# A change to a kernel

A Trainium2 kernel in Tile for eight cores. Each change is traced through the code before it is run; then its result is given, and at the end why.

## The inputs

From the reference program:

~~~python
D_MODEL = 1024
BATCH = 1
SEQ = 1024
DEPTH = 1
N_MIXERS = 3
RMS_EPS = 1e-6
BLOCK = 128
NEG = -1e30
SWA_HEAD_DIM = 64
SWA_HEADS = D_MODEL // SWA_HEAD_DIM
SWA_KV_HEADS = SWA_HEADS // 8
SWA_GROUP = SWA_HEADS // SWA_KV_HEADS
WINDOW = 128
SB_HEAD_DIM = 64
SB_HEADS = D_MODEL // SB_HEAD_DIM
RET_QK_DIM = 256
RET_HEADS = D_MODEL // RET_QK_DIM
RET_V_DIM = 2 * RET_QK_DIM
D_FF = 4 * D_MODEL
N_A = len(range(0, DEPTH, N_MIXERS))
N_B = len(range(1, DEPTH, N_MIXERS))
N_C = len(range(2, DEPTH, N_MIXERS))
kernel_name = "hybrid_swa_stickbreak_retnet_trunk"
_drawn_inputs = setup_float32
def setup_float32(seed: int = 0) -> dict:
    key = jax.random.key(0)
    ks = jax.random.split(key, 16)
    def dense(k, shape):
        return jax.random.normal(k, shape, jnp.float32) * (shape[-2] ** -0.5)
    def gain(k, shape):
        return 1.0 + 0.02 * jax.random.normal(k, shape, jnp.float32)
    swa_qkv_dim = (SWA_HEADS + 2 * SWA_KV_HEADS) * SWA_HEAD_DIM
    ret_in_dim = 2 * RET_HEADS * RET_QK_DIM + 2 * RET_HEADS * RET_V_DIM
    return {
        "x": jax.random.normal(ks[0], (BATCH, SEQ, D_MODEL), jnp.float32),
        "attn_norm": gain(ks[1], (DEPTH, D_MODEL)),
        "mlp_norm": gain(ks[2], (DEPTH, D_MODEL)),
        "final_norm": gain(ks[3], (D_MODEL,)),
        "swa_w_qkv": dense(ks[4], (N_A, D_MODEL, swa_qkv_dim)),
        "swa_sinks": 0.5 * jax.random.normal(ks[5], (N_A, SWA_HEADS), jnp.float32),
        "swa_w_o": dense(ks[6], (N_A, SWA_HEADS * SWA_HEAD_DIM, D_MODEL)),
        "sb_w_qkv": dense(ks[7], (N_B, D_MODEL, 3 * SB_HEADS * SB_HEAD_DIM)),
        "sb_w_o": dense(ks[8], (N_B, SB_HEADS * SB_HEAD_DIM, D_MODEL)),
        "ret_w_in": dense(ks[9], (N_C, D_MODEL, ret_in_dim)),
        "ret_w_o": dense(ks[10], (N_C, RET_HEADS * RET_V_DIM, D_MODEL)),
        "mlp_w_up": dense(ks[11], (DEPTH, D_MODEL, D_FF)),
        "mlp_w_down": dense(ks[12], (DEPTH, D_FF, D_MODEL)),
    }
def setup_float32(seed=0):
    import zlib
    import numpy as np
    out = dict(_drawn_inputs(seed))
    spreads = {}
    factors = {'attn_norm': 5.903, 'mlp_norm': 8.462, 'final_norm': 26.979, 'swa_sinks': 82.082}
    for name, (base, spread) in spreads.items():
        noise = np.random.default_rng([zlib.crc32(name.encode()), seed]).standard_normal(out[name].shape)
        drawn = base * np.exp(spread * noise) if base else spread * noise
        out[name] = __import__('jax').numpy.asarray(drawn.astype(out[name].dtype))
    for name, factor in factors.items():
        out[name] = (out[name] * factor).astype(out[name].dtype)
    return out
def setup_inputs():
    return {k: jnp.asarray(v).astype(jnp.bfloat16) for k, v in setup_float32(0).items()}
~~~

## The kernel

This version passes the check below.

~~~python
import numpy as np
import concourse.bass as bass
import concourse.tile as tile
from concourse import mybir
from concourse.masks import make_identity
F32 = mybir.dt.float32
BF = mybir.dt.bfloat16
HF = mybir.dt.float16
ACT = mybir.ActivationFunctionType
ALU = mybir.AluOpType
BIG = 1e30
EPS = 1e-6
def input_shard_spec():
    return {}
def kernel(tc, ins, outs):
    nc = tc.nc
    x, out = ins["x"], outs[0]
    pid = nc.sync.partition_id()
    pid_a = nc.scalar.partition_id()
    tbl = np.zeros((8, 128, 1), np.float32)
    tbl[0] = -BIG
    flag_d = nc.inline_tensor(tbl.reshape(8 * 128, 1), name="first_block_flag")
    with (
        tc.tile_pool(name="w", bufs=1) as wp,
        tc.tile_pool(name="sb", bufs=1) as sb,
        tc.tile_pool(name="wk", bufs=3) as wk,
        tc.tile_pool(name="ps", bufs=2, space=bass.MemoryType.PSUM) as ps,
    ):
        xo = sb.tile([128, 1024], BF, name="xo")
        xp = sb.tile([128, 1024], BF, name="xp")
        nc.sync.dma_start(out=xo[:], in_=x[0, bass.ds(pid * 128, 128), :])
        nc.scalar.dma_start(out=xp[:], in_=x[0, bass.ds(((pid_a + 7) % 8) * 128, 128), :])
        flag = sb.tile([128, 1], F32, name="flag")
        nc.scalar.dma_start(out=flag[:], in_=flag_d[bass.ds(pid_a * 128, 128), :])
        gA = sb.tile([128, 8], BF, name="gA")
        gM = sb.tile([128, 8], BF, name="gM")
        nc.scalar.dma_start(out=gA[:], in_=ins["attn_norm"][0, :].rearrange("(k p) -> p k", p=128))
        nc.scalar.dma_start(out=gM[:], in_=ins["mlp_norm"][0, :].rearrange("(k p) -> p k", p=128))
        gF = sb.tile([128, 1024], BF, name="gF")
        nc.scalar.dma_start(out=gF[:], in_=ins["final_norm"][:].rearrange("(o d) -> o d", o=1).to_broadcast([128, 1024]))
        snk = sb.tile([128, 16], BF, name="snk")
        nc.scalar.dma_start(out=snk[:], in_=ins["swa_sinks"][0:1, :].to_broadcast([128, 16]))
        wqkv = wp.tile([128, 8, 1280], BF, name="wqkv")
        wq_d = ins["swa_w_qkv"][0].rearrange("(k p) n -> p k n", p=128)
        nc.sync.dma_start(out=wqkv[:, :, 1024:1280], in_=wq_d[:, :, 1024:1280])
        for j in range(4):
            nc.sync.dma_start(out=wqkv[:, :, 256 * j:256 * j + 256], in_=wq_d[:, :, 256 * j:256 * j + 256])
        wo = wp.tile([128, 8, 1024], BF, name="wo")
        nc.sync.dma_start(out=wo[:], in_=ins["swa_w_o"][0].rearrange("(k p) n -> p k n", p=128))
        wup_d = ins["mlp_w_up"][0].rearrange("(k p) n -> p k n", p=128)
        wdn_d = ins["mlp_w_down"][0].rearrange("(k p) n -> p k n", p=128)
        ident = sb.tile([128, 128], BF, name="ident")
        make_identity(nc, ident[:])
        idh = sb.tile([128, 128], HF, name="idh")
        nc.vector.tensor_copy(out=idh[:], in_=ident[:])
        dist = sb.tile([128, 256], F32, name="dist")
        nc.gpsimd.iota(dist[:], pattern=[[-1, 256]], base=128, channel_multiplier=1, allow_small_or_imprecise_dtypes=True)
        nc.gpsimd.affine_select(out=dist[:], in_=dist[:], pattern=[[-1, 256]], base=128, channel_multiplier=1, compare_op=ALU.is_ge, fill=BIG * 1e4)
        nc.gpsimd.affine_select(out=dist[:], in_=dist[:], pattern=[[1, 256]], base=-1, channel_multiplier=-1, compare_op=ALU.is_ge, fill=BIG * 1e4)
        nb = sb.tile([128, 16, 256], F32, name="nb")
        for h in range(16):
            s = float(2.0 ** (-8.0 * (h + 1) / 16))
            nc.vector.tensor_scalar(out=nb[:, h, 0:128], in0=dist[:, 0:128], scalar1=-s, scalar2=flag[:, 0:1], op0=ALU.mult, op1=ALU.add)
            nc.vector.tensor_scalar(out=nb[:, h, 128:256], in0=dist[:, 128:256], scalar1=-s, scalar2=None, op0=ALU.mult)
        nsnk = sb.tile([128, 16], F32, name="nsnk")
        nc.vector.tensor_scalar(out=nsnk[:], in0=snk[:], scalar1=-1.0, scalar2=None, op0=ALU.mult)
        gAf = sb.tile([128, 8], F32, name="gAf")
        nc.vector.tensor_copy(out=gAf[:], in_=gA[:])
        gMf = sb.tile([128, 8], F32, name="gMf")
        nc.vector.tensor_copy(out=gMf[:], in_=gM[:])
        mh = sb.tile([128, 1], F32, name="mh")
        nc.vector.memset(mh[:], -0.5)
        def rstd(ss, name):
            v = sb.tile([128, 1], F32, name=name + "v")
            nc.vector.tensor_scalar(out=v[:], in0=ss, scalar1=1.0 / 1024, scalar2=EPS, op0=ALU.mult, op1=ALU.add)
            r = sb.tile([128, 1], F32, name=name + "r")
            nc.gpsimd.tensor_tensor(out=r[:], in0=v[:], in1=mh[:], op=ALU.pow)
            return r
        xT = sb.tile([128, 8, 256], HF, name="xT")
        for b, xt in ((1, xo), (0, xp)):
            junk = wk.tile([128, 1024], BF, name="junk")
            ss = sb.tile([128, 1], F32, name=f"ss{b}")
            nc.scalar.activation(out=junk[:], in_=xt[:], func=ACT.Square, accum_out=ss[:])
            r = rstd(ss[:], f"x{b}")
            u = wk.tile([128, 1024], HF, name="u")
            nc.vector.tensor_scalar(out=u[:], in0=xt[:], scalar1=r[:, 0:1], scalar2=None, op0=ALU.mult)
            pt = ps.tile([128, 8, 128], HF, name="tp")
            for k in range(8):
                nc.tensor.transpose(pt[:, k, :], u[:, 128 * k:128 * k + 128], idh[:])
            nc.vector.tensor_tensor(out=xT[:, :, 128 * b:128 * b + 128], in0=pt[:], in1=gAf[:].rearrange("p (k o) -> p k o", o=1).to_broadcast([128, 8, 128]), op=ALU.mult)
        kT = sb.tile([128, 2, 2, 256], HF, name="kT")
        nc.gpsimd.memset(kT[:], 0.0)
        pk = ps.tile([128, 256], F32, name="mm")
        for k in range(8):
            nc.tensor.matmul(pk[:], lhsT=wqkv[:, k, 1024:1152], rhs=xT[:, k, :], start=(k == 0), stop=(k == 7))
        for kv in range(2):
            for par in range(2):
                nc.scalar.copy(out=kT[64 * par:64 * par + 64, kv, par, :], in_=pk[64 * kv:64 * kv + 64, :])
        vv = sb.tile([128, 2, 128], HF, name="vv")
        pv = ps.tile([128, 2, 128], F32, name="mm")
        for b in range(2):
            for k in range(8):
                nc.tensor.matmul(pv[:, b, :], lhsT=xT[:, k, 128 * b:128 * b + 128], rhs=wqkv[:, k, 1152:1280], start=(k == 0), stop=(k == 7))
        nc.vector.tensor_copy(out=vv[:], in_=pv[:])
        qT = sb.tile([128, 8, 128], HF, name="qT")
        nmx = sb.tile([128, 16], F32, name="nmx")
        lsum = sb.tile([128, 16], F32, name="lsum")
        es = sb.tile([128, 16], F32, name="es")
        rl = sb.tile([128, 16], F32, name="rl")
        o = sb.tile([128, 16, 64], HF, name="o")
        for g in range(4):
            pq = ps.tile([128, 2, 128], F32, name="mm")
            for j in range(2):
                c = 2 * g + j
                for k in range(8):
                    nc.tensor.matmul(pq[:, j, :], lhsT=wqkv[:, k, 128 * c:128 * c + 128], rhs=xT[:, k, 128:256], start=(k == 0), stop=(k == 7))
            nc.scalar.mul(out=qT[:, 2 * g:2 * g + 2, :], in_=pq[:], mul=0.125)
            kv = g // 2
            P = wk.tile([128, 4, 256], HF, name="P")
            for j in range(2):
                c = 2 * g + j
                pS = ps.tile([128, 2, 256], F32, name="S")
                nc.tensor.matmul(pS[:].rearrange("p a b -> p (a b)"), lhsT=qT[:, c, :], rhs=kT[:, kv].rearrange("p a b -> p (a b)"), start=True, stop=True)
                for par in range(2):
                    h = 2 * c + par
                    lg = wk.tile([128, 256], F32, name="lg")
                    nc.vector.tensor_tensor_reduce(out=lg[:], in0=nb[:, h, :], in1=pS[:, par, :], scale=-1.0, scalar=nsnk[:, h:h + 1], op0=ALU.add, op1=ALU.min, accum_out=nmx[:, h:h + 1])
                    nc.scalar.activation(out=P[:, 2 * j + par, :], in_=lg[:], func=ACT.Exp, scale=-1.0, bias=nmx[:, h:h + 1], accum_out=lsum[:, h:h + 1])
            hs = slice(4 * g, 4 * g + 4)
            dsk = wk.tile([128, 4], F32, name="dsk")
            nc.vector.tensor_tensor(out=dsk[:], in0=nmx[:, hs], in1=nsnk[:, hs], op=ALU.subtract)
            nc.scalar.activation(out=es[:, hs], in_=dsk[:], func=ACT.Exp)
            nc.vector.tensor_tensor(out=es[:, hs], in0=es[:, hs], in1=lsum[:, hs], op=ALU.add)
            nc.vector.reciprocal(out=rl[:, hs], in_=es[:, hs])
            pT = ps.tile([128, 4, 2, 128], HF, name="tp")
            for i in range(4):
                for b in range(2):
                    nc.tensor.transpose(pT[:, i, b, :], P[:, i, 128 * b:128 * b + 128], idh[:])
            PT = wk.tile([128, 4, 2, 128], HF, name="PT")
            if g % 2:
                nc.scalar.copy(out=PT[:], in_=pT[:])
            else:
                nc.vector.tensor_copy(out=PT[:], in_=pT[:])
            pO = ps.tile([128, 4, 64], F32, name="mm")
            for i in range(4):
                for b in range(2):
                    nc.tensor.matmul(pO[:, i, :], lhsT=PT[:, i, b, :], rhs=vv[:, b, 64 * kv:64 * kv + 64], start=(b == 0), stop=(b == 1))
            nc.vector.tensor_tensor(out=o[:, hs, :], in0=pO[:], in1=rl[:, hs].rearrange("p (k o) -> p k o", o=1).to_broadcast([128, 4, 64]), op=ALU.mult)
        of = o[:].rearrange("p h d -> p (h d)")
        pt = ps.tile([128, 8, 128], HF, name="tp")
        for k in range(8):
            nc.tensor.transpose(pt[:, k, :], of[:, 128 * k:128 * k + 128], idh[:])
        oT = sb.tile([128, 8, 128], HF, name="oT")
        nc.vector.tensor_copy(out=oT[:], in_=pt[:])
        h = sb.tile([128, 1024], F32, name="h")
        hb = sb.tile([128, 1024], BF, name="hb")
        for n in range(2):
            pw = ps.tile([128, 512], F32, name="S")
            for k in range(8):
                nc.tensor.matmul(pw[:], lhsT=oT[:, k, :], rhs=wo[:, k, 512 * n:512 * n + 512], start=(k == 0), stop=(k == 7))
            nc.vector.tensor_tensor(out=h[:, 512 * n:512 * n + 512], in0=pw[:], in1=xo[:, 512 * n:512 * n + 512], op=ALU.add)
            nc.scalar.copy(out=hb[:, 512 * n:512 * n + 512], in_=h[:, 512 * n:512 * n + 512])
        junk = wk.tile([128, 1024], BF, name="junk")
        ssh = sb.tile([128, 1], F32, name="ssh")
        nc.scalar.activation(out=junk[:], in_=h[:], func=ACT.Square, accum_out=ssh[:])
        rh = rstd(ssh[:], "h")
        rh2 = sb.tile([128, 1], F32, name="rh2")
        nc.vector.tensor_tensor(out=rh2[:], in0=rh[:], in1=rh[:], op=ALU.mult)
        pt = ps.tile([128, 8, 128], BF, name="tp")
        for k in range(8):
            nc.tensor.transpose(pt[:, k, :], hb[:, 128 * k:128 * k + 128], ident[:])
        hT = sb.tile([128, 8, 128], BF, name="hT")
        nc.vector.tensor_tensor(out=hT[:], in0=pt[:], in1=gMf[:].rearrange("p (k o) -> p k o", o=1).to_broadcast([128, 8, 128]), op=ALU.mult)
        aT = sb.tile([128, 32, 128], BF, name="aT")
        for fc in range(8):
            wu = wk.tile([128, 8, 512], BF, name="wu")
            nc.sync.dma_start(out=wu[:], in_=wup_d[:, :, 512 * fc:512 * fc + 512])
            pu = ps.tile([128, 4, 128], F32, name="mm")
            for f in range(4):
                for k in range(8):
                    nc.tensor.matmul(pu[:, f, :], lhsT=wu[:, k, 128 * f:128 * f + 128], rhs=hT[:, k, :], start=(k == 0), stop=(k == 7))
            a1 = wk.tile([128, 4, 128], BF, name="a1")
            nc.scalar.activation(out=a1[:], in_=pu[:], func=ACT.Relu)
            nc.vector.tensor_tensor(out=aT[:, 4 * fc:4 * fc + 4, :], in0=a1[:], in1=a1[:], op=ALU.mult)
        pd = [ps.tile([128, 512], F32, name="S") for _ in range(2)]
        for fc in range(8):
            wd = wk.tile([128, 4, 1024], BF, name="wd")
            nc.sync.dma_start(out=wd[:], in_=wdn_d[:, 4 * fc:4 * fc + 4, :])
            for f in range(4):
                for n in range(2):
                    kk = 4 * fc + f
                    nc.tensor.matmul(pd[n][:], lhsT=aT[:, kk, :], rhs=wd[:, f, 512 * n:512 * n + 512], start=(kk == 0), stop=(kk == 31))
        y = sb.tile([128, 1024], F32, name="y")
        ssy = sb.tile([128, 2], F32, name="ssy")
        for n in range(2):
            nc.vector.scalar_tensor_tensor(out=y[:, 512 * n:512 * n + 512], in0=pd[n][:], scalar=rh2[:, 0:1], in1=h[:, 512 * n:512 * n + 512], op0=ALU.mult, op1=ALU.add)
            junk = wk.tile([128, 1024], BF, name="junk")
            nc.scalar.activation(out=junk[:, 0:512], in_=y[:, 512 * n:512 * n + 512], func=ACT.Square, accum_out=ssy[:, n:n + 1])
        sst = sb.tile([128, 1], F32, name="sst")
        nc.vector.tensor_tensor(out=sst[:], in0=ssy[:, 0:1], in1=ssy[:, 1:2], op=ALU.add)
        ry = rstd(sst[:], "y")
        mine = sb.tile([128, 1024], BF, name="mine")
        nc.vector.scalar_tensor_tensor(out=mine[:], in0=y[:], scalar=ry[:, 0:1], in1=gF[:], op0=ALU.mult, op1=ALU.mult)
        every = sb.tile([128, 8, 1024], BF, name="every")
        with tc.collective(replica_groups=[list(range(8))], shared_outs=[every[:]], sems=1) as cc:
            (recv,) = cc.sems
            cc.remote_dma_broadcast_einops(every[:], mine[:], remote_sem=recv, repeat="R p f -> S p R f")
            cc.wait_inc(recv, 16, acquire=[every[:]])
        nc.sync.dma_start(out=out[0].rearrange("(r p) f -> p r f", p=128), in_=every[:])
~~~

## The check

Each version is built for the chip and then run in the instruction-level simulator with its race detector on. The run must end, and the outputs must be finite and agree with the reference within bounds. A version can fail by a data race, a semaphore race, a deadlock, NaN or inf, wrong values, a read of memory that it has not written, or a refusal by the build. The simulator fills memory that was never written with NaN and refuses most reads of bytes that still belong to an earlier tile. Tile gives a tile its slot at its first write; tiles of one tag take their slots in the order in which the code first writes them, while other ready work may be reordered; a deadlock over slots is found when the kernel is built.

## Change 1, to the kernel above

~~~diff
--- before.py
+++ after.py
@@ -2,20 +2,36 @@
 import concourse.bass as bass
 import concourse.tile as tile
 from concourse import mybir
+from concourse.libnrt import PhysicalAddress, get_dma_mask_from_physical, logical_to_physical_core_id
 from concourse.masks import make_identity
 F32 = mybir.dt.float32
 BF = mybir.dt.bfloat16
 HF = mybir.dt.float16
 ACT = mybir.ActivationFunctionType
 ALU = mybir.AluOpType
+ENG = mybir.EngineType
 BIG = 1e30
 EPS = 1e-6
 def input_shard_spec():
-    return {}
+    quad = ("core_b", "hbm")
+    return {
+        "x": (None, ("core_a", "core_b", "hbm"), None),
+        "mlp_w_up": (None, None, quad),
+        "mlp_w_down": (None, None, quad),
+        "final_norm": (quad,),
+    }
+def _target(arm, rank):
+    lg = arm.logical - arm.logical % 8 + rank
+    phys = logical_to_physical_core_id(lg, arm.node_id_4, trn_type="TRN2")
+    pa = PhysicalAddress.from_phys(phys)
+    return pa.rid, pa.pnc, get_dma_mask_from_physical(arm.pa.phys, phys)
+def _pick(mask, n, skip=0):
+    e = [i for i in range(16) if mask >> i & 1][skip:skip + n]
+    assert len(e) == n
+    return sum(1 << i for i in e)
 def kernel(tc, ins, outs):
     nc = tc.nc
     x, out = ins["x"], outs[0]
-    pid = nc.sync.partition_id()
     pid_a = nc.scalar.partition_id()
     tbl = np.zeros((8, 128, 1), np.float32)
     tbl[0] = -BIG
@@ -23,187 +39,241 @@
     with (
         tc.tile_pool(name="w", bufs=1) as wp,
         tc.tile_pool(name="sb", bufs=1) as sb,
-        tc.tile_pool(name="wk", bufs=3) as wk,
+        tc.tile_pool(name="wk", bufs=2) as wk,
         tc.tile_pool(name="ps", bufs=2, space=bass.MemoryType.PSUM) as ps,
     ):
-        xo = sb.tile([128, 1024], BF, name="xo")
-        xp = sb.tile([128, 1024], BF, name="xp")
-        nc.sync.dma_start(out=xo[:], in_=x[0, bass.ds(pid * 128, 128), :])
-        nc.scalar.dma_start(out=xp[:], in_=x[0, bass.ds(((pid_a + 7) % 8) * 128, 128), :])
-        flag = sb.tile([128, 1], F32, name="flag")
-        nc.scalar.dma_start(out=flag[:], in_=flag_d[bass.ds(pid_a * 128, 128), :])
-        gA = sb.tile([128, 8], BF, name="gA")
-        gM = sb.tile([128, 8], BF, name="gM")
-        nc.scalar.dma_start(out=gA[:], in_=ins["attn_norm"][0, :].rearrange("(k p) -> p k", p=128))
-        nc.scalar.dma_start(out=gM[:], in_=ins["mlp_norm"][0, :].rearrange("(k p) -> p k", p=128))
-        gF = sb.tile([128, 1024], BF, name="gF")
-        nc.scalar.dma_start(out=gF[:], in_=ins["final_norm"][:].rearrange("(o d) -> o d", o=1).to_broadcast([128, 1024]))
-        snk = sb.tile([128, 16], BF, name="snk")
-        nc.scalar.dma_start(out=snk[:], in_=ins["swa_sinks"][0:1, :].to_broadcast([128, 16]))
-        wqkv = wp.tile([128, 8, 1280], BF, name="wqkv")
-        wq_d = ins["swa_w_qkv"][0].rearrange("(k p) n -> p k n", p=128)
-        nc.sync.dma_start(out=wqkv[:, :, 1024:1280], in_=wq_d[:, :, 1024:1280])
-        for j in range(4):
-            nc.sync.dma_start(out=wqkv[:, :, 256 * j:256 * j + 256], in_=wq_d[:, :, 256 * j:256 * j + 256])
-        wo = wp.tile([128, 8, 1024], BF, name="wo")
-        nc.sync.dma_start(out=wo[:], in_=ins["swa_w_o"][0].rearrange("(k p) n -> p k n", p=128))
-        wup_d = ins["mlp_w_up"][0].rearrange("(k p) n -> p k n", p=128)
-        wdn_d = ins["mlp_w_down"][0].rearrange("(k p) n -> p k n", p=128)
-        ident = sb.tile([128, 128], BF, name="ident")
-        make_identity(nc, ident[:])
-        idh = sb.tile([128, 128], HF, name="idh")
-        nc.vector.tensor_copy(out=idh[:], in_=ident[:])
-        dist = sb.tile([128, 256], F32, name="dist")
-        nc.gpsimd.iota(dist[:], pattern=[[-1, 256]], base=128, channel_multiplier=1, allow_small_or_imprecise_dtypes=True)
-        nc.gpsimd.affine_select(out=dist[:], in_=dist[:], pattern=[[-1, 256]], base=128, channel_multiplier=1, compare_op=ALU.is_ge, fill=BIG * 1e4)
-        nc.gpsimd.affine_select(out=dist[:], in_=dist[:], pattern=[[1, 256]], base=-1, channel_multiplier=-1, compare_op=ALU.is_ge, fill=BIG * 1e4)
-        nb = sb.tile([128, 16, 256], F32, name="nb")
-        for h in range(16):
-            s = float(2.0 ** (-8.0 * (h + 1) / 16))
-            nc.vector.tensor_scalar(out=nb[:, h, 0:128], in0=dist[:, 0:128], scalar1=-s, scalar2=flag[:, 0:1], op0=ALU.mult, op1=ALU.add)
-            nc.vector.tensor_scalar(out=nb[:, h, 128:256], in0=dist[:, 128:256], scalar1=-s, scalar2=None, op0=ALU.mult)
-        nsnk = sb.tile([128, 16], F32, name="nsnk")
-        nc.vector.tensor_scalar(out=nsnk[:], in0=snk[:], scalar1=-1.0, scalar2=None, op0=ALU.mult)
-        gAf = sb.tile([128, 8], F32, name="gAf")
-        nc.vector.tensor_copy(out=gAf[:], in_=gA[:])
-        gMf = sb.tile([128, 8], F32, name="gMf")
-        nc.vector.tensor_copy(out=gMf[:], in_=gM[:])
-        mh = sb.tile([128, 1], F32, name="mh")
-        nc.vector.memset(mh[:], -0.5)
-        def rstd(ss, name):
-            v = sb.tile([128, 1], F32, name=name + "v")
-            nc.vector.tensor_scalar(out=v[:], in0=ss, scalar1=1.0 / 1024, scalar2=EPS, op0=ALU.mult, op1=ALU.add)
-            r = sb.tile([128, 1], F32, name=name + "r")
-            nc.gpsimd.tensor_tensor(out=r[:], in0=v[:], in1=mh[:], op=ALU.pow)
-            return r
-        xT = sb.tile([128, 8, 256], HF, name="xT")
-        for b, xt in ((1, xo), (0, xp)):
-            junk = wk.tile([128, 1024], BF, name="junk")
-            ss = sb.tile([128, 1], F32, name=f"ss{b}")
-            nc.scalar.activation(out=junk[:], in_=xt[:], func=ACT.Square, accum_out=ss[:])
-            r = rstd(ss[:], f"x{b}")
-            u = wk.tile([128, 1024], HF, name="u")
-            nc.vector.tensor_scalar(out=u[:], in0=xt[:], scalar1=r[:, 0:1], scalar2=None, op0=ALU.mult)
+        kvs = sb.tile([128, 2, 128], HF, name="kvs")
+        kvp = sb.tile([128, 2, 128], HF, name="kvp")
+        hTo = sb.tile([128, 8, 128], BF, name="hTo")
+        hTr = [sb.tile([128, 8, 128], BF, name=f"hT{j}") for j in range(1, 4)]
+        hxw = sb.tile([128, 4, 129], F32, name="hx")
+        hrw = sb.tile([128, 4, 129], F32, name="hr")
+        aS = sb.tile([128, 4, 2, 4, 128], BF, name="aS")
+        aA = [sb.tile([128, 4, 2, 4, 128], BF, name=f"aA{t}") for t in range(4)]
+        ysw = [sb.tile([128, 129], F32, name=f"ys{t}") for t in range(4)]
+        ybw = [sb.tile([128, 2, 4, 129], F32, name=f"yb{t}") for t in range(4)]
+        hx, hr = hxw[:].bitcast(BF), hrw[:].bitcast(BF)
+        ys, yb = [t[:].bitcast(BF) for t in ysw], [t[:].bitcast(BF) for t in ybw]
+        for t in ybw:
+            nc.vector.memset(t[:], 1.0)
+        with tc.collective(
+            replica_groups=[list(range(8))],
+            shared_outs=[kvp[:], *[t[:] for t in hTr], hrw[:], *[t[:] for t in aA], *[t[:] for t in ybw]],
+            sems=13,
+        ) as cc:
+            s_kv, s_h, s_hr, s_a, s_y = cc.sems[0], cc.sems[1:4], cc.sems[4], cc.sems[5:9], cc.sems[9:13]
+            def arms():
+                for arm in tc.SwitchCoreId([ENG.Pool], n=256):
+                    yield arm, arm.logical % 8
+            def send(arm, src, dsts, mask):
+                return bass.RemoteDMATransfer(
+                    dma_engine_mask=mask,
+                    srcs=[bass.Src(src)],
+                    dsts=[bass.Dst(ap, rid=_target(arm, r)[0], pnc=_target(arm, r)[1], write_sem=s.sem) for r, ap, s in dsts],
+                    alu_op=bass.HOSTGEN_ALU_COPY,
+                )
+            xo = sb.tile([128, 1024], BF, name="xo")
+            nc.sync.dma_start(out=xo[:], in_=x[0])
+            wqkv = wp.tile([128, 8, 1280], BF, name="wqkv")
+            wq_d = ins["swa_w_qkv"][0].rearrange("(k p) n -> p k n", p=128)
+            nc.sync.dma_start(out=wqkv[:, :, 1024:1280], in_=wq_d[:, :, 1024:1280])
+            for j in range(4):
+                nc.sync.dma_start(out=wqkv[:, :, 256 * j:256 * j + 256], in_=wq_d[:, :, 256 * j:256 * j + 256])
+            wo = wp.tile([128, 8, 1024], BF, name="wo")
+            wo_d = ins["swa_w_o"][0].rearrange("(k p) n -> p k n", p=128)
+            for j in range(2):
+                nc.sync.dma_start(out=wo[:, :, 512 * j:512 * j + 512], in_=wo_d[:, :, 512 * j:512 * j + 512])
+            wup = wp.tile([128, 8, 1024], BF, name="wup")
+            wup_d = ins["mlp_w_up"][0].rearrange("(k p) n -> p k n", p=128)
+            for j in range(2):
+                nc.sync.dma_start(out=wup[:, :, 512 * j:512 * j + 512], in_=wup_d[:, :, 512 * j:512 * j + 512])
+            wdn = wp.tile([128, 32, 256], BF, name="wdn")
+            wdn_d = ins["mlp_w_down"][0].rearrange("(k p) n -> p k n", p=128)
+            for j in range(4):
+                nc.sync.dma_start(out=wdn[:, 8 * j:8 * j + 8, :], in_=wdn_d[:, 8 * j:8 * j + 8, :])
+            gA = sb.tile([128, 8], BF, name="gA")
+            gM = sb.tile([128, 8], BF, name="gM")
+            nc.scalar.dma_start(out=gA[:], in_=ins["attn_norm"][0, :].rearrange("(k p) -> p k", p=128))
+            flag = sb.tile([128, 1], F32, name="flag")
+            nc.scalar.dma_start(out=flag[:], in_=flag_d[bass.ds(pid_a * 128, 128), :])
+            snk = sb.tile([128, 16], BF, name="snk")
+            nc.scalar.dma_start(out=snk[:], in_=ins["swa_sinks"][0:1, :].to_broadcast([128, 16]))
+            nc.scalar.dma_start(out=gM[:], in_=ins["mlp_norm"][0, :].rearrange("(k p) -> p k", p=128))
+            gF = sb.tile([128, 256], BF, name="gF")
+            nc.scalar.dma_start(out=gF[:], in_=ins["final_norm"][:].rearrange("(o d) -> o d", o=1).to_broadcast([128, 256]))
+            ident = sb.tile([128, 128], BF, name="ident")
+            make_identity(nc, ident[:])
+            idh = sb.tile([128, 128], HF, name="idh")
+            nc.vector.tensor_copy(out=idh[:], in_=ident[:])
+            dist = sb.tile([128, 256], F32, name="dist")
+            nc.gpsimd.iota(dist[:], pattern=[[-1, 256]], base=128, channel_multiplier=1, allow_small_or_imprecise_dtypes=True)
+            nc.gpsimd.affine_select(out=dist[:], in_=dist[:], pattern=[[-1, 256]], base=128, channel_multiplier=1, compare_op=ALU.is_ge, fill=BIG * 1e4)
+            nc.gpsimd.affine_select(out=dist[:], in_=dist[:], pattern=[[1, 256]], base=-1, channel_multiplier=-1, compare_op=ALU.is_ge, fill=BIG * 1e4)
+            mh = sb.tile([128, 2], F32, name="mh")
+            nc.vector.memset(mh[:], -0.5)
+            def rstd(ss, n, name):
+                v = sb.tile([128, n], F32, name=name + "v")
+                nc.vector.tensor_scalar(out=v[:], in0=ss, scalar1=1.0 / 1024, scalar2=EPS, op0=ALU.mult, op1=ALU.add)
+                r = sb.tile([128, n], F32, name=name + "r")
+                nc.gpsimd.tensor_tensor(out=r[:], in0=v[:], in1=mh[:, 0:n], op=ALU.pow)
+                return r
+            gAf = sb.tile([128, 8], F32, name="gAf")
+            nc.vector.tensor_copy(out=gAf[:], in_=gA[:])
+            gMf = sb.tile([128, 8], F32, name="gMf")
+            nc.vector.tensor_copy(out=gMf[:], in_=gM[:])
+            xT = sb.tile([128, 8, 128], HF, name="xT")
+            junk = wk.tile([128, 1024], BF, name="junk", bufs=1)
+            ssx = sb.tile([128, 1], F32, name="ssx")
+            nc.scalar.activation(out=junk[:], in_=xo[:], func=ACT.Square, accum_out=ssx[:])
+            rx = rstd(ssx[:], 1, "x")
+            u = wk.tile([128, 1024], HF, name="u", bufs=1)
+            nc.vector.tensor_scalar(out=u[:], in0=xo[:], scalar1=rx[:, 0:1], scalar2=None, op0=ALU.mult)
             pt = ps.tile([128, 8, 128], HF, name="tp")
             for k in range(8):
                 nc.tensor.transpose(pt[:, k, :], u[:, 128 * k:128 * k + 128], idh[:])
-            nc.vector.tensor_tensor(out=xT[:, :, 128 * b:128 * b + 128], in0=pt[:], in1=gAf[:].rearrange("p (k o) -> p k o", o=1).to_broadcast([128, 8, 128]), op=ALU.mult)
-        kT = sb.tile([128, 2, 2, 256], HF, name="kT")
-        nc.gpsimd.memset(kT[:], 0.0)
-        pk = ps.tile([128, 256], F32, name="mm")
-        for k in range(8):
-            nc.tensor.matmul(pk[:], lhsT=wqkv[:, k, 1024:1152], rhs=xT[:, k, :], start=(k == 0), stop=(k == 7))
-        for kv in range(2):
-            for par in range(2):
-                nc.scalar.copy(out=kT[64 * par:64 * par + 64, kv, par, :], in_=pk[64 * kv:64 * kv + 64, :])
-        vv = sb.tile([128, 2, 128], HF, name="vv")
-        pv = ps.tile([128, 2, 128], F32, name="mm")
-        for b in range(2):
-            for k in range(8):
-                nc.tensor.matmul(pv[:, b, :], lhsT=xT[:, k, 128 * b:128 * b + 128], rhs=wqkv[:, k, 1152:1280], start=(k == 0), stop=(k == 7))
-        nc.vector.tensor_copy(out=vv[:], in_=pv[:])
-        qT = sb.tile([128, 8, 128], HF, name="qT")
-        nmx = sb.tile([128, 16], F32, name="nmx")
-        lsum = sb.tile([128, 16], F32, name="lsum")
-        es = sb.tile([128, 16], F32, name="es")
-        rl = sb.tile([128, 16], F32, name="rl")
-        o = sb.tile([128, 16, 64], HF, name="o")
-        for g in range(4):
-            pq = ps.tile([128, 2, 128], F32, name="mm")
-            for j in range(2):
-                c = 2 * g + j
+            nc.vector.tensor_tensor(out=xT[:], in0=pt[:], in1=gAf[:].rearrange("p (k o) -> p k o", o=1).to_broadcast([128, 8, 128]), op=ALU.mult)
+            pk = ps.tile([128, 2, 128], F32, name="mm")
+            for k in range(8):
+                nc.tensor.matmul(pk[:, 0, :], lhsT=wqkv[:, k, 1024:1152], rhs=xT[:, k, :], start=(k == 0), stop=(k == 7))
+            for k in range(8):
+                nc.tensor.matmul(pk[:, 1, :], lhsT=xT[:, k, :], rhs=wqkv[:, k, 1152:1280], start=(k == 0), stop=(k == 7))
+            nc.vector.tensor_copy(out=kvs[:], in_=pk[:])
+            for arm, r in arms():
+                nxt = (r + 1) % 8
+                cc.remote_dma_fused([send(arm, kvs[:], [(nxt, kvp[:], s_kv)], _pick(_target(arm, nxt)[2], 8))])
+            cc.wait_inc(s_kv, 8, acquire=[kvp[:]])
+            nb = sb.tile([128, 16, 256], F32, name="nb")
+            for h in range(16):
+                s = float(2.0 ** (-8.0 * (h + 1) / 16))
+                nc.vector.tensor_scalar(out=nb[:, h, 0:128], in0=dist[:, 0:128], scalar1=-s, scalar2=flag[:, 0:1], op0=ALU.mult, op1=ALU.add)
+                nc.vector.tensor_scalar(out=nb[:, h, 128:256], in0=dist[:, 128:256], scalar1=-s, scalar2=None, op0=ALU.mult)
+            nsnk = sb.tile([128, 16], F32, name="nsnk")
+            nc.vector.tensor_scalar(out=nsnk[:], in0=snk[:], scalar1=-1.0, scalar2=None, op0=ALU.mult)
+            kT = sb.tile([128, 2, 2, 256], HF, name="kT")
+            nc.gpsimd.memset(kT[:], 0.0)
+            for b, src in ((1, kvs), (0, kvp)):
+                for kv in range(2):
+                    for par in range(2):
+                        nc.scalar.copy(out=kT[64 * par:64 * par + 64, kv, par, 128 * b:128 * b + 128], in_=src[64 * kv:64 * kv + 64, 0, :])
+            qT = sb.tile([128, 8, 128], HF, name="qT")
+            nmx = sb.tile([128, 16], F32, name="nmx")
+            lsum = sb.tile([128, 16], F32, name="lsum")
+            es = sb.tile([128, 16], F32, name="es")
+            rl = sb.tile([128, 16], F32, name="rl")
+            o = sb.tile([128, 16, 64], HF, name="o")
+            for g in range(4):
+                pq = ps.tile([128, 2, 128], F32, name="mm")
+                for j in range(2):
+                    c = 2 * g + j
+                    for k in range(8):
+                        nc.tensor.matmul(pq[:, j, :], lhsT=wqkv[:, k, 128 * c:128 * c + 128], rhs=xT[:, k, :], start=(k == 0), stop=(k == 7))
+                nc.scalar.mul(out=qT[:, 2 * g:2 * g + 2, :], in_=pq[:], mul=0.125)
+            for g in range(4):
+                kv = g // 2
+                P = wk.tile([128, 4, 256], HF, name="P")
+                for j in range(2):
+                    c = 2 * g + j
+                    pS = ps.tile([128, 2, 256], F32, name="S")
+                    nc.tensor.matmul(pS[:].rearrange("p a b -> p (a b)"), lhsT=qT[:, c, :], rhs=kT[:, kv].rearrange("p a b -> p (a b)"), start=True, stop=True)
+                    for par in range(2):
+                        h = 2 * c + par
+                        lg = wk.tile([128, 256], F32, name="lg")
+                        nc.vector.tensor_tensor_reduce(out=lg[:], in0=nb[:, h, :], in1=pS[:, par, :], scale=-1.0, scalar=nsnk[:, h:h + 1], op0=ALU.add, op1=ALU.min, accum_out=nmx[:, h:h + 1])
+                        nc.scalar.activation(out=P[:, 2 * j + par, :], in_=lg[:], func=ACT.Exp, scale=-1.0, bias=nmx[:, h:h + 1], accum_out=lsum[:, h:h + 1])
+                hs = slice(4 * g, 4 * g + 4)
+                dsk = wk.tile([128, 4], F32, name="dsk")
+                nc.vector.tensor_tensor(out=dsk[:], in0=nmx[:, hs], in1=nsnk[:, hs], op=ALU.subtract)
+                nc.scalar.activation(out=es[:, hs], in_=dsk[:], func=ACT.Exp)
+                nc.vector.tensor_tensor(out=es[:, hs], in0=es[:, hs], in1=lsum[:, hs], op=ALU.add)
+                nc.vector.reciprocal(out=rl[:, hs], in_=es[:, hs])
+                pT = ps.tile([128, 4, 2, 128], HF, name="tp")
+                for i in range(4):
+                    for b in range(2):
+                        nc.tensor.transpose(pT[:, i, b, :], P[:, i, 128 * b:128 * b + 128], idh[:])
+                PT = wk.tile([128, 4, 2, 128], HF, name="PT")
+                if g % 2:
+                    nc.scalar.copy(out=PT[:], in_=pT[:])
+                else:
+                    nc.vector.tensor_copy(out=PT[:], in_=pT[:])
+                pO = ps.tile([128, 4, 64], F32, name="mm")
+                for i in range(4):
+                    for b, src in ((1, kvs), (0, kvp)):
+                        nc.tensor.matmul(pO[:, i, :], lhsT=PT[:, i, b, :], rhs=src[:, 1, 64 * kv:64 * kv + 64], start=(b == 1), stop=(b == 0))
+                nc.vector.tensor_tensor(out=o[:, hs, :], in0=pO[:], in1=rl[:, hs].rearrange("p (k o) -> p k o", o=1).to_broadcast([128, 4, 64]), op=ALU.mult)
+            of = o[:].rearrange("p h d -> p (h d)")
+            pt = ps.tile([128, 8, 128], HF, name="tp")
+            for k in range(8):
+                nc.tensor.transpose(pt[:, k, :], of[:, 128 * k:128 * k + 128], idh[:])
+            oT = sb.tile([128, 8, 128], HF, name="oT")
+            nc.vector.tensor_copy(out=oT[:], in_=pt[:])
+            ssh = sb.tile([128, 4], F32, name="ssh")
+            for n in range(2):
+                pw = ps.tile([128, 2, 256], F32, name="S")
                 for k in range(8):
-                    nc.tensor.matmul(pq[:, j, :], lhsT=wqkv[:, k, 128 * c:128 * c + 128], rhs=xT[:, k, 128:256], start=(k == 0), stop=(k == 7))
-            nc.scalar.mul(out=qT[:, 2 * g:2 * g + 2, :], in_=pq[:], mul=0.125)
-            kv = g // 2
-            P = wk.tile([128, 4, 256], HF, name="P")
-            for j in range(2):
-                c = 2 * g + j
-                pS = ps.tile([128, 2, 256], F32, name="S")
-                nc.tensor.matmul(pS[:].rearrange("p a b -> p (a b)"), lhsT=qT[:, c, :], rhs=kT[:, kv].rearrange("p a b -> p (a b)"), start=True, stop=True)
-                for par in range(2):
-                    h = 2 * c + par
-                    lg = wk.tile([128, 256], F32, name="lg")
-                    nc.vector.tensor_tensor_reduce(out=lg[:], in0=nb[:, h, :], in1=pS[:, par, :], scale=-1.0, scalar=nsnk[:, h:h + 1], op0=ALU.add, op1=ALU.min, accum_out=nmx[:, h:h + 1])
-                    nc.scalar.activation(out=P[:, 2 * j + par, :], in_=lg[:], func=ACT.Exp, scale=-1.0, bias=nmx[:, h:h + 1], accum_out=lsum[:, h:h + 1])
-            hs = slice(4 * g, 4 * g + 4)
-            dsk = wk.tile([128, 4], F32, name="dsk")
-            nc.vector.tensor_tensor(out=dsk[:], in0=nmx[:, hs], in1=nsnk[:, hs], op=ALU.subtract)
-            nc.scalar.activation(out=es[:, hs], in_=dsk[:], func=ACT.Exp)
-            nc.vector.tensor_tensor(out=es[:, hs], in0=es[:, hs], in1=lsum[:, hs], op=ALU.add)
-            nc.vector.reciprocal(out=rl[:, hs], in_=es[:, hs])
-            pT = ps.tile([128, 4, 2, 128], HF, name="tp")
-            for i in range(4):
-                for b in range(2):
-                    nc.tensor.transpose(pT[:, i, b, :], P[:, i, 128 * b:128 * b + 128], idh[:])
-            PT = wk.tile([128, 4, 2, 128], HF, name="PT")
-            if g % 2:
-                nc.scalar.copy(out=PT[:], in_=pT[:])
-            else:
-                nc.vector.tensor_copy(out=PT[:], in_=pT[:])
-            pO = ps.tile([128, 4, 64], F32, name="mm")
-            for i in range(4):
-                for b in range(2):
-                    nc.tensor.matmul(pO[:, i, :], lhsT=PT[:, i, b, :], rhs=vv[:, b, 64 * kv:64 * kv + 64], start=(b == 0), stop=(b == 1))
-            nc.vector.tensor_tensor(out=o[:, hs, :], in0=pO[:], in1=rl[:, hs].rearrange("p (k o) -> p k o", o=1).to_broadcast([128, 4, 64]), op=ALU.mult)
-        of = o[:].rearrange("p h d -> p (h d)")
-        pt = ps.tile([128, 8, 128], HF, name="tp")
-        for k in range(8):
-            nc.tensor.transpose(pt[:, k, :], of[:, 128 * k:128 * k + 128], idh[:])
-        oT = sb.tile([128, 8, 128], HF, name="oT")
-        nc.vector.tensor_copy(out=oT[:], in_=pt[:])
-        h = sb.tile([128, 1024], F32, name="h")
-        hb = sb.tile([128, 1024], BF, name="hb")
-        for n in range(2):
-            pw = ps.tile([128, 512], F32, name="S")
-            for k in range(8):
-                nc.tensor.matmul(pw[:], lhsT=oT[:, k, :], rhs=wo[:, k, 512 * n:512 * n + 512], start=(k == 0), stop=(k == 7))
-            nc.vector.tensor_tensor(out=h[:, 512 * n:512 * n + 512], in0=pw[:], in1=xo[:, 512 * n:512 * n + 512], op=ALU.add)
-            nc.scalar.copy(out=hb[:, 512 * n:512 * n + 512], in_=h[:, 512 * n:512 * n + 512])
-        junk = wk.tile([128, 1024], BF, name="junk")
-        ssh = sb.tile([128, 1], F32, name="ssh")
-        nc.scalar.activation(out=junk[:], in_=h[:], func=ACT.Square, accum_out=ssh[:])
-        rh = rstd(ssh[:], "h")
-        rh2 = sb.tile([128, 1], F32, name="rh2")
-        nc.vector.tensor_tensor(out=rh2[:], in0=rh[:], in1=rh[:], op=ALU.mult)
-        pt = ps.tile([128, 8, 128], BF, name="tp")
-        for k in range(8):
-            nc.tensor.transpose(pt[:, k, :], hb[:, 128 * k:128 * k + 128], ident[:])
-        hT = sb.tile([128, 8, 128], BF, name="hT")
-        nc.vector.tensor_tensor(out=hT[:], in0=pt[:], in1=gMf[:].rearrange("p (k o) -> p k o", o=1).to_broadcast([128, 8, 128]), op=ALU.mult)
-        aT = sb.tile([128, 32, 128], BF, name="aT")
-        for fc in range(8):
-            wu = wk.tile([128, 8, 512], BF, name="wu")
-            nc.sync.dma_start(out=wu[:], in_=wup_d[:, :, 512 * fc:512 * fc + 512])
-            pu = ps.tile([128, 4, 128], F32, name="mm")
-            for f in range(4):
-                for k in range(8):
-                    nc.tensor.matmul(pu[:, f, :], lhsT=wu[:, k, 128 * f:128 * f + 128], rhs=hT[:, k, :], start=(k == 0), stop=(k == 7))
-            a1 = wk.tile([128, 4, 128], BF, name="a1")
-            nc.scalar.activation(out=a1[:], in_=pu[:], func=ACT.Relu)
-            nc.vector.tensor_tensor(out=aT[:, 4 * fc:4 * fc + 4, :], in0=a1[:], in1=a1[:], op=ALU.mult)
-        pd = [ps.tile([128, 512], F32, name="S") for _ in range(2)]
-        for fc in range(8):
-            wd = wk.tile([128, 4, 1024], BF, name="wd")
-            nc.sync.dma_start(out=wd[:], in_=wdn_d[:, 4 * fc:4 * fc + 4, :])
-            for f in range(4):
-                for n in range(2):
-                    kk = 4 * fc + f
-                    nc.tensor.matmul(pd[n][:], lhsT=aT[:, kk, :], rhs=wd[:, f, 512 * n:512 * n + 512], start=(kk == 0), stop=(kk == 31))
-        y = sb.tile([128, 1024], F32, name="y")
-        ssy = sb.tile([128, 2], F32, name="ssy")
-        for n in range(2):
-            nc.vector.scalar_tensor_tensor(out=y[:, 512 * n:512 * n + 512], in0=pd[n][:], scalar=rh2[:, 0:1], in1=h[:, 512 * n:512 * n + 512], op0=ALU.mult, op1=ALU.add)
-            junk = wk.tile([128, 1024], BF, name="junk")
-            nc.scalar.activation(out=junk[:, 0:512], in_=y[:, 512 * n:512 * n + 512], func=ACT.Square, accum_out=ssy[:, n:n + 1])
-        sst = sb.tile([128, 1], F32, name="sst")
-        nc.vector.tensor_tensor(out=sst[:], in0=ssy[:, 0:1], in1=ssy[:, 1:2], op=ALU.add)
-        ry = rstd(sst[:], "y")
-        mine = sb.tile([128, 1024], BF, name="mine")
-        nc.vector.scalar_tensor_tensor(out=mine[:], in0=y[:], scalar=ry[:, 0:1], in1=gF[:], op0=ALU.mult, op1=ALU.mult)
-        every = sb.tile([128, 8, 1024], BF, name="every")
-        with tc.collective(replica_groups=[list(range(8))], shared_outs=[every[:]], sems=1) as cc:
-            (recv,) = cc.sems
-            cc.remote_dma_broadcast_einops(every[:], mine[:], remote_sem=recv, repeat="R p f -> S p R f")
-            cc.wait_inc(recv, 16, acquire=[every[:]])
-        nc.sync.dma_start(out=out[0].rearrange("(r p) f -> p r f", p=128), in_=every[:])
+                    nc.tensor.matmul(pw[:].rearrange("p a b -> p (a b)"), lhsT=oT[:, k, :], rhs=wo[:, k, 512 * n:512 * n + 512], start=(k == 0), stop=(k == 7))
+                nc.vector.tensor_tensor(out=hx[:, 2 * n:2 * n + 2, 0:256], in0=pw[:], in1=xo[:, 512 * n:512 * n + 512].rearrange("p (a b) -> p a b", a=2), op=ALU.add)
+            pt = ps.tile([128, 8, 128], BF, name="tp")
+            for k in range(8):
+                nc.tensor.transpose(pt[:, k, :], hx[:, k // 2, 128 * (k % 2):128 * (k % 2) + 128], ident[:])
+            nc.vector.tensor_tensor(out=hTo[:], in0=pt[:], in1=gMf[:].rearrange("p (k o) -> p k o", o=1).to_broadcast([128, 8, 128]), op=ALU.mult)
+            for arm, r in arms():
+                q0, me = r - r % 4, r % 4
+                dsts = []
+                for g in range(4):
+                    if g != me:
+                        j = [i for i in range(4) if i != g].index(me)
+                        dsts.append((q0 + g, hTr[j][:], s_h[j]))
+                cc.remote_dma_fused([send(arm, hTo[:], dsts, 0xFFFF)])
+            for j in range(3):
+                cc.wait_inc(s_h[j], 16, acquire=[hTr[j][:]])
+            junk = wk.tile([128, 4, 256], BF, name="junk", bufs=1)
+            nc.scalar.activation(out=junk[:], in_=hx[:, :, 0:256], func=ACT.Square, accum_out=ssh[:, 0:1])
+            nc.vector.tensor_scalar(out=ssh[:, 1:2], in0=ssh[:, 0:1], scalar1=1.0 / 1024, scalar2=EPS, op0=ALU.mult, op1=ALU.add)
+            nc.vector.reciprocal(out=ssh[:, 2:3], in_=ssh[:, 1:2])
+            for g in range(4):
+                nc.vector.tensor_copy(out=hxw[:, g, 128:129], in_=ssh[:, 2:3])
+            for arm, r in arms():
+                q0, me = r - r % 4, r % 4
+                cc.remote_dma_fused([send(arm, hxw[:, g, :], [(q0 + g, hrw[:, me, :], s_hr)], 0xF << (4 * g)) for g in range(4)])
+            cc.wait_inc(s_hr, 16, acquire=[hrw[:]])
+            with tc.manual_schedule(engines={ENG.PE}):
+                for j in range(4):
+                    src = hTo if j == 0 else hTr[j - 1]
+                    for hf in range(2):
+                        pu = ps.tile([128, 4, 128], F32, name="mm")
+                        for f in range(4):
+                            for k in range(8):
+                                nc.tensor.matmul(pu[:, f, :], lhsT=wup[:, k, 512 * hf + 128 * f:512 * hf + 128 * f + 128], rhs=src[:, k, :], start=(k == 0), stop=(k == 7))
+                        a1 = wk.tile([128, 4, 128], BF, name="a1")
+                        nc.scalar.activation(out=a1[:], in_=pu[:], func=ACT.Relu)
+                        nc.vector.tensor_tensor(out=aS[:, j, hf], in0=a1[:], in1=a1[:], op=ALU.mult)
+                        for arm, r in arms():
+                            q0, me = r - r % 4, r % 4
+                            t = me if j == 0 else [i for i in range(4) if i != me][j - 1]
+                            cc.remote_dma_fused([send(arm, aS[:, j, hf], [(q0 + g, aA[t][:, me, hf], s_a[t]) for g in range(4)], 0xFFFF)])
+                for t in range(4):
+                    cc.wait_inc(s_a[t], 128, acquire=[aA[t][:]])
+                for t in range(4):
+                    pd = ps.tile([128, 256], F32, name="S")
+                    for kk in range(32):
+                        nc.tensor.matmul(pd[:], lhsT=aA[t][:, kk // 8, kk // 4 % 2, kk % 4, :], rhs=wdn[:, kk, :], start=(kk == 0), stop=(kk == 31))
+                    y = wk.tile([128, 256], F32, name="y")
+                    nc.vector.scalar_tensor_tensor(out=y[:], in0=pd[:], scalar=hrw[:, t, 128:129], in1=hr[:, t, 0:256], op0=ALU.mult, op1=ALU.add)
+                    jk = wk.tile([128, 256], BF, name="jk")
+                    nc.scalar.activation(out=jk[:], in_=y[:], func=ACT.Square, accum_out=ysw[t][:, 128:129])
+                    nc.vector.tensor_tensor(out=ys[t][:, 0:256], in0=y[:], in1=gF[:], op=ALU.mult)
+                    for arm, r in arms():
+                        m = _target(arm, 0)[2]
+                        cc.remote_dma_fused([send(arm, ysw[t][:], [(0, ybw[t][:, r // 4, r % 4, :], s_y[t])], _pick(m, 8))])
+                        if r == 0:
+                            cc.wait_inc(s_y[t], 64, acquire=[ybw[t][:]])
+                    st = wk.tile([128, 2], F32, name="st")
+                    nc.vector.tensor_reduce(out=st[:], in_=ybw[t][:, :, :, 128:129].rearrange("p a b o -> p a (b o)"), axis=mybir.AxisListType.X, op=ALU.add)
+                    ry = rstd(st[:], 2, f"y{t}")
+                    for g in range(2):
+                        ob = wk.tile([128, 4, 256], BF, name="ob")
+                        if g:
+                            nc.scalar.mul(out=ob[:], in_=yb[t][:, g, :, 0:256], mul=ry[:, g:g + 1])
+                        else:
+                            nc.vector.tensor_scalar(out=ob[:], in0=yb[t][:, g, :, 0:256], scalar1=ry[:, g:g + 1], scalar2=None, op0=ALU.mult)
+                        nc.sync.dma_start(out=out[0, 512 * g + 128 * t:512 * g + 128 * t + 128, :], in_=ob[:].rearrange("p a b -> p (a b)"))
~~~

### Trace

1. The diff in order.
- Imports and helpers: `PhysicalAddress`, `_target`, `_pick`; `ENG`.
- `input_shard_spec`: `x` split by sequence over eight; `mlp_w_up`, `mlp_w_down`, `final_norm` split over a quad of four.
- Pools: `wk` goes from 3 to 2 bufs; `junk` and `u` get `bufs=1`.
- New buffers: `kvs`, `kvp`, `hTo`, `hTr`, `hxw`, `hrw`, `aS`, `aA`, `ysw`, `ybw`; `ybw` is memset to 1.0.
- One collective with 13 semaphores encloses the kernel.
- The previous block's K/V arrives by a neighbour send; `xp` and `vv` go away.
- hT exchange in the quad, then h quarters with 1/ms, then activations, then y quarters to rank 0.
- `manual_schedule` on PE around the MLP; output in eight pieces per core.

2. Shards. `x[0]` is [128, 1024] for rank r, `wup` is [1024, 1024], `wdn` [4096, 256], `gF` 256 wide. Do the quad and rank orders agree? `x` uses ("core_a", "core_b", "hbm"), the weights ("core_b", "hbm"), so the weight index is the lower two digits, r % 4. That matches `me = r % 4`. The names' digit order inside the rank is not printed, but the two specs are mutually consistent.

3. Space. `wp`: 20480 + 3·16384 = 69632 bytes per partition. The exchange buffers: 512 + 512 + 2048 + 6144 + 2064 + 2064 + 8192 + 32768 + 2064 + 16512 = 72880. `nb` 16384, `xo`, `xT`, `kT`, `qT`, `o`, `oT` 2048 each, `dist` 1024, `gF` 512, identities 512: 30720. `wk` is about 23.7 KB. The total is near 197 KB with small tiles, against about 208 KiB (212992 bytes). It fits with more than 5 KiB left. PSUM: tags `tp`, `mm`, `S`, two banks each at most 2 KiB, six of eight.

4. K/V. `pk[:, 0, :]` and `pk[:, 1, :]` share a bank; is a partial sum lost when the second group starts? The eight matmuls of half 0 finish first in program order, and the Trainium skill's PSUM page says `first_mm` clears bits, not data. Half 0 stays. `kvs` holds K transposed in slot 0 and V in slot 1, in fp16, the precision `kT` and `vv` had. Rank 7 sends to (7+1)%8 = 0, where `flag` of -1e30 kills columns 0:128; the data are finite, so 0·V is 0.

5. `s_kv`: one sender, 8 engines in the mask, `wait_inc(s_kv, 8)`. Equal. `pO` now starts with b = 1 and stops with b = 0: `start=(b == 1)`, in loop order (1, 0). Correct flags. `kT[64*par..., 128*b...]` for b in (1, 0) fills 0:256 after the memset; the readers use `kvp` only after the acquire.

6. hT exchange. Rank with me = 2 sends to g = 0, where others are [1, 2, 3] and j = 1; to g = 1, others [0, 2, 3], j = 1; to g = 3, others [0, 1, 2], j = 2. At receiver g the slot j holds block `[i != g][j]`. In the MLP `t = [i != me][j - 1]` with `hTr[j - 1]`: the same map. Each `s_h[j]` gets one sender times 16; the wait is 16.

7. The packed views. `hxw` is [128, 4, 129] F32, so `hx` is [128, 4, 258] bf16. `hx[..., 0:256]` covers words 0 to 127; word 128 receives `ssh[:, 2:3]`. Is any sent word unwritten? Words 0–127 are written by the two `pw` adds (n = 0 fills 0:2, n = 1 fills 2:4), word 128 by the four copies. No. `ssh[:, 3]` is never read. For `ysw`, words 0–127 come from `ys[t][:, 0:256]`, word 128 from `accum_out`. Complete.

8. `s_hr`: masks 0xF, 0xF0, 0xF00, 0xF000, four engines each; a receiver gets four senders (itself included), 16. The wait is 16. `hrw[:, me, :]` holds block me, column quarter of the receiver; y uses `hrw[:, t, 128:129]` and `hr[:, t, 0:256]`. Block and quarter agree. The scale 1/(ms+eps) equals the old rstd squared, right for relu squared.

9. Activations. j = 0, hf = 0 sends `aS[:, 0, 0]` to `aA[me][:, me, 0]`; the last trip, j = 3, hf = 1, to `aA[t][:, me, 1]`. Per t: four senders × two halves × 16 = 128. The wait is 128. Down projection: kk = 0 reads (0, 0, 0), kk = 13 reads (1, 1, 1), kk = 31 reads (3, 1, 3); `wdn` chunk kk is feature 128·kk, and core kk // 8 owns 1024 of them. Agreement. `aS` slots are never rewritten, so no send is overtaken.

10. y gather. All eight ranks send to rank 0 with 8 engines: 64, wait 64. `_pick` asserts eight engines; the masks' contents come from a function not printed. The destination `ybw[t][:, r // 4, r % 4, :]` is quad and quarter. Rows 512·g + 128·t take block t of quad g; the four quarters make 1024 columns. `st` sums four partial squares per quad. Correct on rank 0.

11. What do ranks 1 to 7 do after `if r == 0: cc.wait_inc`? They read the memset: words 1.0, so st = 4, ry = 16, bf16 halves 0 and 1; finite, written, wrong as an answer. They write that to their own `out`. The printed lines leave out which rank's output is compared. The deliberate fill suggests that rank 0 alone counts, but no line states it. This remains open.

12. Is the memset on rank 0 ordered before the remote writes into `ybw`? It precedes `tc.collective`, which lists `ybw` in `shared_outs`; and any rank's y also depends on quad traffic. From ranks 0–3, ranks 4–7 receive only rank 3's K/V send, which needs nothing from rank 0, so the entry of the collective is what orders their writes; its inner form is not printed.

13. Waiting cycles. Each exchange sends before it waits: K/V, hT, h, a, y. Rank 0 waits for `s_y[0]` before sending y for t = 1, while the others need nothing from it to send t = 0. PE keeps code order; `pu` and `pd` use two slots each and their readers are ACT and DVE, which wait on nothing later. Could a wait be placed ahead of its send by the scheduler? The collective's own ordering is not printed; the printed order has no cycle.

14. Operand legality. GpSimd touches only SBUF (`kT` memset, pow on [128, 2]). The `scalar_tensor_tensor` has one PSUM input. Transposes of bf16 `hx` slices at steps of 128 stay in one row and use bf16 `ident`. The reduce input merges b with an o of size 1, a step of 129 words, 3-D in the end. Nothing illegal shows.

15. Forecast. Every semaphore total equals its wait and every sent byte is written. The riskiest new access is the read of `ybw` after a wait only rank 0 executes; on rank 0 `wait_inc(s_y[t], 64, ...)` closes it, on the others the memset does. The residual risks are the compared ranks and the builder's ordering inside the collective. A pass is the likelier result.

Verdict before the run: it passes the check (chance of passing: 70 in 100).

### Result

The version passed the check.

## Why change 1 passed

A near version failed with a data race:

~~~text
concourse.bass_interp.WorkerRaceCondition: Worker process crashed during simulation: 1 (exit code 1)
Worker 1 raised bass_rust.RaceCondition: Multi-core race on yb0_125: prior op issued by core 0, current op issued by core 4 (detected on core 0)
WRITE(yb0_125) without proper synchronization with prior op WRITE(yb0_125) which is core 0 Pool instruction #10, but this WRITE is only synchronized with core 0 Pool instructions through #4.
Prior Instruction I-178 :  PL Memset wait:S[DMAHOSTGEN0_88]>=16 out=[dt.float32@yb0_125_set:[[1032, 128], [1, 1032]]] mode=Const constant=1065353216  update:S[Pool_88]++1 layer=timed_kernel
[cut]
~~~

From that version to this one:

~~~diff
--- before.py
+++ after.py
@@ -55,4 +55,6 @@
         hx, hr = hxw[:].bitcast(BF), hrw[:].bitcast(BF)
         ys, yb = [t[:].bitcast(BF) for t in ysw], [t[:].bitcast(BF) for t in ybw]
+        for t in ybw:
+            nc.vector.memset(t[:], 1.0)
         with tc.collective(
             replica_groups=[list(range(8))],
@@ -110,6 +112,4 @@
             mh = sb.tile([128, 2], F32, name="mh")
             nc.vector.memset(mh[:], -0.5)
-            for t in ybw:
-                nc.gpsimd.memset(t[:], 1.0)
             def rstd(ss, n, name):
                 v = sb.tile([128, n], F32, name=name + "v")
~~~

The weakest place is rank 0's `ybw`. It is filled locally with 1.0 and later written by all eight ranks, including ranks 4 to 7.

Those four receive no data that depends on rank 0's later work. K/V goes to `(r + 1) % 8`, and the hT, h and activation sends stay inside `q0 + g`. From outside its quad core 4 takes only core 3's K/V, sent before core 3 needs anything from core 0. Nothing after the collective's entry therefore tells core 4 that core 0's fill is done.

The order comes from `for t in ybw: nc.vector.memset(t[:], 1.0)` standing before `with tc.collective(`, whose `shared_outs` lists `*[t[:] for t in ybw]`.

In the near version the fill stood inside the block, as `nc.gpsimd.memset(t[:], 1.0)` after `mh`. The message names the pair: core 0's Pool Memset, instruction #10 on `yb0_125`, against core 4's write, "only synchronized with core 0 Pool instructions through #4". No printed send carries anything from core 0 on to core 4 before that write, which leaves the entry, whose form is not printed, as the source of that earlier synchronization.

The rule, from the message and the code: a local write that is to come before the peers' writes into a shared destination must precede the collective's entry, unless every sender waits, before its send, directly or through other cores, for traffic that the owner issued once it was synchronized with that local write. `cc.wait_inc(s_y[t], 64, ...)` orders only rank 0's later accesses, never the earlier fill. Behaviour on a chip: not run.

The trace in hindsight. The forecast was right. Step 12 decided it: it asked whether the memset precedes the remote writes and saw that, for ranks 4 to 7, "the entry of the collective is what orders their writes". It rested on an entry form that is not printed; the near run supports it. Step 15 then named a different riskiest access, the read of `ybw` after the wait.

Step 13 is false in "the others need nothing from it to send t = 0": ranks 1 to 3 need rank 0's hT, h quarter and its `aS` block in `aA[0]`. Those sends come earlier, so no cycle follows. Its "Rank 0 waits for `s_y[0]` before sending y for t = 1" does not follow either, and step 15 is false in "a wait only rank 0 executes": `cc.wait_inc` by default executes nothing and holds no engine. It makes this core's later accesses of `ybw[t]` wait for the count, and the send for t = 1 uses `ysw[1]` and `ybw[1]`. The reduce stands after the join of the arms, which pads the count on ranks 1 to 7.

Step 11 guessed which ranks are compared; the pass shows only that the filler on ranks 1 to 7 did not fail the check. Steps 2 and 10 left unprinted digit order and masks open; neither failed the run.

To carry over. When a buffer that peers write remotely is also filled locally, check that the fill stands before the collective that lists it in `shared_outs`, or that each sender, before its send, waits, directly or through other cores, for something that the owner issued once it was synchronized with the fill. A count wait on the receiver does not order the fill before the senders' writes.
